# A change to a kernel

A Trainium2 kernel in Tile for eight cores. Each change is traced through the code before it is run; then its result is given, and at the end why.

## The inputs

From the reference program:

~~~python
D_MODEL = 1024
BATCH = 1
SEQ = 512
DEPTH = 1
EPS = 1e-6
ROPE_THETA = 10000.0
NEG_INF = -1e30
SWA_HEADS = 8
SWA_KV_HEADS = 2
SWA_GROUP = SWA_HEADS // SWA_KV_HEADS
SWA_HEAD_DIM = 64
SWA_WINDOW = 128
SWA_BLOCK = 128
MLA_HEADS = 8
MLA_Q_RANK = 256
MLA_KV_RANK = 128
MLA_NOPE_DIM = 64
MLA_ROPE_DIM = 32
MLA_V_DIM = 64
MLA_QK_DIM = MLA_NOPE_DIM + MLA_ROPE_DIM
MLA_Q_BLOCK = 128
SWA_WIDTH = SWA_HEADS * SWA_HEAD_DIM
MLA_WIDTH = MLA_HEADS * MLA_V_DIM
MIX_WIDTH = SWA_WIDTH + MLA_WIDTH
IN_SIZES = (SWA_HEADS * SWA_HEAD_DIM,
            SWA_KV_HEADS * SWA_HEAD_DIM,
            SWA_KV_HEADS * SWA_HEAD_DIM,
            MLA_Q_RANK,
            MLA_KV_RANK,
            MLA_ROPE_DIM)
IN_WIDTH = int(sum(IN_SIZES))
IN_SPLITS = tuple(int(v) for v in np.cumsum(IN_SIZES)[:-1])
PEER_HEADS = 8
PEER_N_KEYS = 128
PEER_EXPERTS = PEER_N_KEYS * PEER_N_KEYS
PEER_QUERY_DIM = 256
PEER_HALF_DIM = PEER_QUERY_DIM // 2
PEER_TOPK = 16
PEER_TOKEN_BLOCK = 128
def setup_float32(seed: int = 0) -> dict:
    key = jax.random.key(0)
    ks = jax.random.split(key, 20)
    f32 = jnp.float32
    nrm = lambda k, shape, s: jax.random.normal(k, shape, f32) * s
    L, D = DEPTH, D_MODEL
    return {
        "x": nrm(ks[0], (BATCH, SEQ, D), 1.0),
        "c": nrm(ks[1], (BATCH, D), 1.0),
        "w_ada": nrm(ks[2], (L, D, N_MOD * D), D ** -0.5),
        "b_ada": nrm(ks[3], (L, N_MOD * D), 0.01),
        "w_in": nrm(ks[4], (L, D, IN_WIDTH), D ** -0.5),
        "swa_sink": nrm(ks[5], (L, SWA_HEADS), 0.5),
        "mla_q_norm": 1.0 + nrm(ks[6], (L, MLA_Q_RANK), 0.02),
        "w_mla_q_up": nrm(ks[7], (L, MLA_Q_RANK, MLA_HEADS * MLA_QK_DIM), MLA_Q_RANK ** -0.5),
        "mla_kv_norm": 1.0 + nrm(ks[8], (L, MLA_KV_RANK), 0.02),
        "w_mla_kv_up": nrm(ks[9], (L, MLA_KV_RANK, MLA_HEADS * (MLA_NOPE_DIM + MLA_V_DIM)), MLA_KV_RANK ** -0.5),
        "out_norm_swa": 1.0 + nrm(ks[10], (L, SWA_WIDTH), 0.02),
        "out_norm_mla": 1.0 + nrm(ks[11], (L, MLA_WIDTH), 0.02),
        "w_out": nrm(ks[12], (L, MIX_WIDTH, D), MIX_WIDTH ** -0.5),
        "w_peer_query": nrm(ks[13], (L, D, PEER_HEADS * PEER_QUERY_DIM), D ** -0.5),
        "peer_sub_keys": nrm(ks[14], (L, PEER_HEADS, 2, PEER_N_KEYS, PEER_HALF_DIM), PEER_HALF_DIM ** -0.5),
        "peer_expert_u": nrm(ks[15], (L, PEER_EXPERTS, D), D ** -0.5),
        "peer_expert_v": nrm(ks[16], (L, PEER_EXPERTS, D), PEER_HEADS ** -0.5),
        "final_norm": 1.0 + nrm(ks[17], (D,), 0.02),
    }
def setup_float32(seed=0):
    import zlib
    import numpy as np
    out = dict(_drawn_inputs(seed))
    spreads = {}
    factors = {'b_ada': 2.931,
     'swa_sink': 8.0,
     'mla_q_norm': 8.0,
     'mla_kv_norm': 4.85,
     'out_norm_swa': 68.386,
     'out_norm_mla': 72.682,
     'final_norm': 24.993,
     'w_peer_query': 4.53,
     'peer_sub_keys': 4.682,
     'peer_expert_u': 5.101,
     'peer_expert_v': 4.53}
    for name, (base, spread) in spreads.items():
        noise = np.random.default_rng([zlib.crc32(name.encode()), seed]).standard_normal(out[name].shape)
        drawn = base * np.exp(spread * noise) if base else spread * noise
        out[name] = __import__('jax').numpy.asarray(drawn.astype(out[name].dtype))
    for name, factor in factors.items():
        out[name] = (out[name] * factor).astype(out[name].dtype)
    return out
def setup_inputs():
    return {k: jnp.asarray(v).astype(jnp.bfloat16) for k, v in setup_float32(0).items()}
~~~

## The kernel

This version passes the check below. Parts that the changes do not touch are left out, as marked.

~~~python
import ml_dtypes
import numpy as np
import concourse.bass as bass
import concourse.tile as tile
from concourse import mybir
F32, F16, BF16, U32 = mybir.dt.float32, mybir.dt.float16, mybir.dt.bfloat16, mybir.dt.uint32
ACT = mybir.ActivationFunctionType
OP = mybir.AluOpType
AX = mybir.AxisListType
GROUPS = [list(range(8))]
EPS = 1e-6
def input_shard_spec():
    cores = ("core_a", "core_b", "hbm")
    return {
        "w_ada": (None, None, cores),
# ... lines 16 to 28 left out
def constants():
# ... lines 30 to 40 left out
    return dict(
# ... lines 42 to 44 left out
        f16=np.concatenate([np.eye(128), sel, np.tile(np.arange(16), (128, 1)), rot], 1).astype(np.float16),
    )
def kernel(tc, ins, outs):
    nc = tc.nc
    pid = nc.partition_id()
    out = outs[0]
    K = {k: nc.inline_tensor(v, name="table_" + k) for k, v in constants().items()}
    def exchange(dst, src, kind, pattern, stream=None):
        with tc.collective(replica_groups=GROUPS, shared_outs=[dst], sems=1, stream=stream) as cc:
            (recv,) = cc.sems
            inc = cc.remote_dma_broadcast_einops(dst, src, remote_sem=recv, **{kind: pattern})
            cc.wait_inc(recv, inc, acquire=[dst])
    def rstd(out_ap, sum_ap, n):
        p = out_ap.shape[0]
        nc.scalar.activation(out_ap, sum_ap, ACT.Ln, bias=epsc[0:p, :], scale=1.0 / n)
        nc.scalar.activation(out_ap, out_ap, ACT.Exp, scale=-0.5)
    with tc.sbuf_pool(name="const", bufs=1) as cp, tc.psum_pool(name="ps", bufs=6) as pp, tc.psum_pool(
        name="pt", bufs=2
    ) as ptp, tc.sbuf_pool(name="stage", bufs=8) as sp:
        uT = cp.tile([128, 8, 2048], BF16, name="uT")
        wq = cp.tile([128, 8, 256], BF16, name="wq")
        keysT = cp.tile([128, 2, 128], BF16, name="keysT")
        ident = cp.tile([128, 128], F32, name="ident")
        cb = cp.tile([128, 512], BF16, name="cb")
        cf = cp.tile([128, 288], F16, name="cf")
        onesb = cp.tile([128, 128], BF16, name="onesb")
        mod = cp.tile([128, 6, 8], F32, name="mod")
# ... lines 72 to 77 stand in the diff
        h2T = [cp.tile([128, 8, 32], F16, name=f"h2T{g}") for g in range(2)]
        modall = cp.tile([48, 128], F32, name="modall")
        latall = cp.tile([128, 8, 256], F16, name="latall")
        oalls = [cp.tile([128, 8, 32], F16, name=f"oall{g}") for g in range(2)]
        h2all = [cp.tile([128, 8, 256], F16, name=f"h2all{g}") for g in range(2)]
        recvs = [cp.tile([128, 3, 32], F16, name=f"recv{g}") for g in range(2)]
        grs = [cp.tile([128, 8, 16, 32], F16, name=f"gr{g}") for g in range(2)]
        prs = [cp.tile([128, 512], F16, name=f"pr{n}") for n in range(3)]
        actg = [cp.tile([128, 16, 8, 32], F16, name="actg0")]
        scores = [cp.tile([128, 4, 128], F32, name="scores")]
        ijgs = [cp.tile([128, 3, 2, 16], F16, name=f"ijg{g}") for g in range(2)]
        iotaC = cp.tile([128, 128, 16], F16, name="iotaC")
        yalls = [cp.tile([128, 1024], BF16, name=f"yall{n}") for n in range(2)]
        def after(tile_elem, event_elem):
# ... lines 92 to 98 stand in the diff
            crow = ep.tile([8, 128], BF16, name="crow")
            bada = ep.tile([6, 128], BF16, name="bada")
            xo = ep.tile([64, 1024], BF16, name="xo")
            wqup = ep.tile([128, 2, 128], BF16, name="wqup")
            wkv = ep.tile([128, 128], BF16, name="wkv")
            sink = ep.tile([128, 1], BF16, name="sink")
            w_out = ep.tile([128, 8, 1024], BF16, name="w_out")
            wa = [sp.tile([128, 2, 768], BF16, name="stage") for _ in range(4)]
            order = tc.manual_schedule(
                engines={
                    mybir.EngineType.PE,
                    mybir.EngineType.Activation,
                    mybir.EngineType.DVE,
                    mybir.EngineType.SP,
                    mybir.EngineType.Pool,
                }
# ... lines 115 to 146 stand in the diff
            crowf = ep.tile([8, 128], F32, name="rowf")
            nc.vector.tensor_copy(crowf[:], crow[:])
            ccol_p = pp.tile([128, 512], F32, name="ps")
            nc.tensor.transpose(ccol_p[:, 0:8], crowf[:], ident[0:8, 0:8])
            ccol = ep.tile([128, 8], F32, name="ccol")
            nc.vector.tensor_copy(ccol[:], ccol_p[:, 0:8])
            cact = ep.tile([128, 8], F16, name="cact")
            sg = ep.tile([128, 8], F32, name="sg")
            nc.scalar.activation(sg[:], ccol[:], ACT.Exp, scale=-1.0)
            nc.vector.tensor_scalar(sg[:], sg[:], 1.0, None, OP.add)
            nc.vector.reciprocal(sg[:], sg[:])
            nc.vector.tensor_tensor(cact[:], sg[:], ccol[:], OP.mult)
            mod_p = pp.tile([128, 512], F32, name="ps")
            for k in range(8):
                for m in range(6):
                    nc.tensor.matmul(
                        mod_p[:, m : m + 1],
                        lhsT=wa[k // 2][:, k % 2, 128 * m : 128 * m + 128],
                        rhs=cact[:, k : k + 1],
                        start=(k == 0 and m == 0),
                        stop=(k == 7),
                        skip_group_check=True,
                    )
            modc = ep.tile([128, 6], F32, name="modc")
            nc.vector.tensor_copy(modc[:], mod_p[:, 0:6])
            modr_p = pp.tile([128, 512], F32, name="ps")
            nc.tensor.transpose(modr_p[0:6, 0:128], modc[:], ident[:])
# ... lines 174 to 181 stand in the diff
            for i in range(7):
# ... lines 183 to 188 stand in the diff
            nc.sync.dma_start(out=sink[:], in_=ins["swa_sink"][0:1, :].to_broadcast([128, 1]))
            for t in range(4):
                nc.sync.dma_start(
                    out=xo[16 * t : 16 * t + 16, :], in_=ins["x"][0, bass.ds(pid * 16 + 128 * t, 16), :]
                )
            raws = []
            def load_u(q, event):
                raw = sp.tile([128, 2, 1024], BF16, name="stage")
                if event is not None:
                    after(raw[0:1, 0, 0:1], event)
                nc.sync.dma_start(
                    out=raw[:],
                    in_=ins["peer_expert_u"][0, 256 * q : 256 * q + 256, :].rearrange("(e p) d -> p e d", p=128),
                )
                raws.append(raw)
            load_u(0, None)
            ss = ep.tile([128, 4], F32, name="ss")
            rs = ep.tile([128, 4], F32, name="rs")
            hT = ep.tile([128, 8, 512], F16, name="x")
            def square(t):
                if t % 2 == 0:
                    nc.scalar.activation(xn[:, t, :], x[:, t, :], ACT.Square, accum_out=ss[:, t : t + 1])
                else:
                    nc.vector.scalar_tensor_tensor(
                        xn[:, t, :], x[:, t, :], 1.0, x[:, t, :], OP.mult, OP.mult, accum_out=ss[:, t : t + 1]
                    )
            def norm(t):
                rstd(rs[:, t : t + 1], ss[:, t : t + 1], 1024)
                nc.vector.tensor_scalar(xn[:, t, :], x[:, t, :], rs[:, t : t + 1], None, OP.mult)
            def turn_x(t):
                for k in range(8):
                    nc.tensor.transpose(
                        xt_p[k // 2][:, k % 2, 128 * t : 128 * t + 128], xn[:, t, 128 * k : 128 * k + 128], ident16
                    )
            cols_p = pp.tile([128, 512], F32, name="ps")
            nc.tensor.transpose(cols_p[:, 0:11], rowf[:], ident[0:11, 0:11])
# ... lines 225 to 254 stand in the diff
                        hT[:, k, :], xt_p[k // 2][:, k % 2, :], sc1[:, k : k + 1], mod[:, 0, k : k + 1], OP.mult, OP.add
                    )
                else:
                    nc.scalar.activation(
                        hT[:, k, :],
                        xt_p[k // 2][:, k % 2, :],
                        ACT.Identity,
# ... lines 262 to 270 stand in the diff
            kT, qT, kvn = (qks[:, a, :] for a in range(3))
            qTa, kTa = qks[0:64, 4, :], qks[0:64, 5, :]
            pq = pp.tile([128, 512], F32, name="ps")
# ... lines 274 to 288 stand in the diff
                        skip_group_check=True,
                    )
# ... lines 291 to 298 stand in the diff
            )
            kr = ep.tile([128, 4, 16], F16, name="kr")
            nc.vector.tensor_tensor(
                kr[64:128],
                lat_p[64:128, 3, :].rearrange("p (t f) -> p t f", t=4),
                ropet[64:128, 2, :].rearrange("p (t f) -> p t f", t=4)[:, :, bass.ds(pid * 16, 16)],
                OP.mult,
            )
# ... lines 307 to 320 stand in the diff
                lats[:, 1:3, :], latg[:, 1:3, :], latr[:, 1:2, :].to_broadcast([128, 2, 64]), OP.mult
            )
            exchange(latall[:], lats[:].rearrange("p a b -> p (a b)"), "repeat", "R p f -> S p R f", stream="lat")
            lat = latall[:].rearrange("p r (a t f) -> p a t r f", a=4, t=4)
            def load_keys():
                nc.sync.dma_start(out=wq[:], in_=ins["w_peer_query"][0].rearrange("(k p) n -> p k n", p=128))
                nc.sync.dma_start(out=keys[:], in_=ins["peer_sub_keys"][0, 0].rearrange("a n d -> n a d"))
            keys = ep.tile([128, 2, 128], BF16, name="keys")
            sent = lats[0:1, 2, 0:1]
            load_u(1, sent)
            load_u(2, None)
            def load_w_out(pieces):
                for q, ab in pieces:
                    nc.sync.dma_start(
                        out=w_out[64 * ab : 64 * ab + 64, 4 * q : 4 * q + 4, :],
                        in_=ins["w_out"][0, 512 * ab + 256 * q : 512 * ab + 256 * q + 256, :].rearrange(
# ... lines 337 to 344 stand in the diff
                if et is None:
                    return None
                p = ptp.tile([128, 8, 128], BF16, name="pt")
                for k in range(8):
                    nc.tensor.transpose(p[:, k, :], raws[et // 2][:, et % 2, 128 * k : 128 * k + 128], identb)
                return p, uT[:, :, 128 * et : 128 * et + 128]
            def fill_out(job, by="a"):
                if job is None:
                    return
                p, dst = job
                if by == "b":
                    nc.scalar.copy(dst[:, 0:4], p[:, 0:4])
                    nc.vector.tensor_copy(dst[:, 4:8], p[:, 4:8])
                elif by == "d":
                    nc.vector.tensor_copy(dst, p[:])
                else:
                    nc.scalar.copy(dst, p[:])
            def fillers(n, by="a"):
                for i in range(n):
# ... lines 364 to 370 stand in the diff
            nc.tensor.matmul(p[:], lhsT=rot16, rhs=qk[:], start=True, stop=True)
            rb = ep.tile([128, 512], F16, name="tmp", bufs=3)
# ... lines 373 to 390 stand in the diff
            nc.vector.tensor_scalar(sinkf[:, 1:2], sink[:], 8.0, None, OP.mult)
            scB = 96.0 ** -0.5
            vB = ep.tile([128, 4, 64], F16, name="vB")
            class Half:
                pass
            def begin(g):
                h = Half()
                h.g = g
                h.stat = ep.tile([128, 12, 2], F32, name="stat", bufs=2)
                h.PB = ep.tile([128, 2, 512], F16, name="PB", bufs=2)
# ... lines 401 to 403 left out
                h.oT = ep.tile([128, 8, 2, 16], F16, name="oT", bufs=2)
# ... lines 405 to 410 left out
            def scores_a(h):
                h.sA = []
                for i in range(2):
                    n = 2 * h.g + i
                    lo, w = h.spans[i]
                    p = pp.tile([128, 512], F32, name="ps")
# ... lines 417 to 425 left out
                    for m, (col, mk) in enumerate(masks):
# ... lines 427 to 429 left out
                            rhs=maskb[:, mk : mk + 128],
                            start=False,
                            stop=(m == len(masks) - 1),
                            skip_group_check=True,
                        )
                    h.sA.append(p)
            def max_a(h):
                for i in range(2):
                    m, nm = (h.stat[:, a, i : i + 1] for a in (4, 5))
# ... lines 439 to 452 stand in the diff
                for i in range(2):
                    w = h.spans[i][1]
                    nc.vector.tensor_scalar(
                        h.PA[:, i, 0:w], h.PA[:, i, 0:w], h.stat[:, 7, i : i + 1], None, OP.mult
                    )
            def turn_a(h):
                p = pp.tile([128, 2, 384], F16, name="ps")
                for i in range(2):
                    w = h.spans[i][1]
# ... lines 462 to 469 left out
            def out_a(h):
                oa = pp.tile([128, 512], F32, name="ps")
                for i in range(2):
                    lo, w = h.spans[i]
                    for j in range(w // 128):
                        nc.tensor.matmul(
                            oa[0:64, 128 * i : 128 * i + 128],
                            lhsT=vA[:, lo + j, :],
                            rhs=h.PAT[:, i, 128 * j : 128 * j + 128],
                            start=(j == 0),
                            stop=(j == w // 128 - 1),
                        )
                nc.scalar.copy(h.oT[0:64], tok(oa[0:64, 0:256]))
            def scores_b(h):
                h.sB = []
                for i in range(2):
                    t = 2 * h.g + i
                    p = pp.tile([128, 512], F32, name="ps")
# ... lines 488 to 491 left out
            def softmax_b(h):
                for i in range(2):
                    m, nm, z = (h.stat[:, a, i : i + 1] for a in range(3))
                    p = h.sB[i]
                    nc.vector.reduce_max(m, p[:], AX.X)
                    nc.vector.tensor_scalar(nm, m, -scB, None, OP.mult)
                    nc.scalar.activation(h.PB[:, i, :], p[:], ACT.Exp, bias=nm, scale=scB, accum_out=z)
            def scale_b(h):
                for i in range(2):
                    nc.vector.reciprocal(h.stat[:, 3, i : i + 1], h.stat[:, 2, i : i + 1])
                    nc.vector.tensor_scalar(h.PB[:, i, :], h.PB[:, i, :], h.stat[:, 3, i : i + 1], None, OP.mult)
            def turn_b(h):
                ps = [pp.tile([128, 2, 256], F16, name="ps") for _ in range(2)]
                for j2 in range(2):
                    for i in range(2):
                        for j in range(2):
                            c = 128 * (2 * j2 + j)
                            nc.tensor.transpose(
                                ps[j2][:, j, 128 * i : 128 * i + 128], h.PB[:, i, c : c + 128], ident16
                            )
                nc.scalar.copy(h.PBT[:, 0:2, :], ps[0][:])
                nc.vector.tensor_copy(h.PBT[:, 2:4, :], ps[1][:])
            def out_b(h):
                ob = pp.tile([128, 512], F32, name="ps")
# ... lines 516 to 519 left out
                nc.vector.tensor_copy(h.oT[64:128], tok(ob[64:128, 0:256]))
                exchange(
                    oalls[h.g][:], h.oT[:].rearrange("p s t f -> p s (t f)"), "rearrange", "R P S F -> S P R F",
                    stream="heads",
                )
            bc = lambda a: a.unsqueeze(2).to_broadcast([128, 8, 32])
            bm = lambda a: a.unsqueeze(1).to_broadcast([128, 8, 32])
            def mix(h, meanwhile=lambda: None):
                oall = oalls[h.g]
                og = ep.tile([128, 8, 32], F16, name="og", bufs=2)
                osq = ep.tile([128, 8, 32], BF16, name="osq", bufs=2)
                nc.scalar.activation(osq[:], oall[:], ACT.Square)
                meanwhile()
                nc.vector.tensor_tensor(og[:], oall[:], bc(gmix), OP.mult)
                p = pp.tile([128, 512], F32, name="ps")
                for r in range(8):
                    nc.tensor.matmul(p[:, 0:32], lhsT=halfb, rhs=osq[:, r, :], start=(r == 0), stop=(r == 7))
                mr = ep.tile([128, 32], F32, name="mr", bufs=2)
                rstd(mr[:], p[:, 0:32], 512)
                h.og, h.mr = og, mr
            def mix_end(h):
                h.mixT = ep.tile([128, 8, 32], F16, name="mixT", bufs=2)
                nc.vector.tensor_tensor(h.mixT[:], h.og[:], bm(h.mr[:]), OP.mult)
            def residual(h):
                xg = x2T[:, :, 32 * h.g : 32 * h.g + 32]
                xf = ep.tile([128, 8, 32], F32, name="xf")
                xp = pp.tile([128, 8, 32], F32, name="ps")
                for n in range(8):
                    for r in range(8):
                        nc.tensor.matmul(
                            xp[:, n, :],
                            lhsT=w_out[:, r, 128 * n : 128 * n + 128],
# ... lines 552 to 555 left out
                nc.vector.tensor_tensor(xf[:], xp[:], bc(mod[:, 2, :]), OP.mult)
                nc.vector.tensor_tensor(xg, xf[:], xoT[:, :, 32 * h.g : 32 * h.g + 32], OP.add)
            def second_norm(h, meanwhile=lambda: None):
                xg = x2T[:, :, 32 * h.g : 32 * h.g + 32]
                xsq = ep.tile([128, 8, 32], BF16, name="xsq", bufs=2)
                nc.scalar.activation(xsq[:], xg, ACT.Square)
                x2s = ep.tile([128, 8, 32], F32, name="x2s")
                nc.vector.tensor_tensor(x2s[:], xg, bc(sc2[:]), OP.mult)
                p = pp.tile([128, 512], F32, name="ps")
                for n in range(8):
                    nc.tensor.matmul(p[:, 0:32], lhsT=onesb[:], rhs=xsq[:, n, :], start=(n == 0), stop=(n == 7))
                r2 = ep.tile([128, 32], F32, name="r2", bufs=2)
                rstd(r2[:], p[:, 0:32], 1024)
                meanwhile()
                nc.vector.tensor_tensor(x2s[:], x2s[:], bm(r2[:]), OP.mult)
                nc.vector.tensor_tensor(h2T[h.g][:], x2s[:], bc(mod[:, 3, :]), OP.add)
                exchange(
                    h2all[h.g][:],
                    h2T[h.g][:].rearrange("p a b -> p (a b)"),
                    "repeat",
                    "R p f -> S p R f",
                    stream="h2",
                )
# ... lines 579 to 585 left out
            def queries_mm(g):
                held[g] = [pp.tile([128, 512], F32, name="ps") for _ in range(2)]
# ... lines 588 to 596 left out
            def queries_a(g, pool):
                qh = pool.tile([128, 2, 256], F16, **spare(pool, "qh"))
                for a in range(2):
                    nc.scalar.copy(
# ... lines 601 to 604 left out
            def queries_b(g):
                qh = held[g]
                p = pp.tile([128, 4, 128], F32, name="ps")
# ... lines 608 to 616 left out
                nc.scalar.copy(scores[g][:], p[:])
# ... lines 618 to 632 left out
            def find(g, pool):
# ... lines 634 to 642 left out
                nc.vector.tensor_tensor(
                    cand[:],
                    vals[:, 0:2, :].unsqueeze(3).to_broadcast([128, 2, 16, 16]),
                    vals[:, 2:4, :].unsqueeze(2).to_broadcast([128, 2, 16, 16]),
# ... lines 647 to 661 left out
                nc.vector.tensor_tensor(e[:], best[:], best[:, :, 0:1].to_broadcast([128, 2, 16]), OP.subtract)
                nc.scalar.activation(e[:], e[:], ACT.Tanh, scale=0.5)
                pq = pool.tile([128, 4, 16], U32, name="pq")
                nc.vector.tensor_scalar(pq[:, 0:2, :], pos[:], 4, None, OP.logical_shift_right)
                nc.vector.tensor_scalar(pq[:, 2:4, :], pos[:], 15, None, OP.bitwise_and)
                pqf = pool.tile([128, 4, 16], F16, name="pqf")
                nc.vector.tensor_copy(pqf[:], pq[:])
                yield
                eq = pool.tile([128, 4, 16, 16], F16, **spare(pool, "eq"))
                wide = lambda a: a.to_broadcast([128, 4, 16, 16])
# ... lines 672 to 677 left out
                nc.vector.tensor_scalar(em[:], e[:], -1.0, 1.0, OP.mult, OP.add)
                nc.vector.tensor_tensor(eq[:], eq[:], wide(idxf[:].unsqueeze(2)), OP.mult)
# ... lines 680 to 686 left out
                nc.vector.scalar_tensor_tensor(e[:], e[:], 1.0, em[:], OP.add, OP.mult)
                nc.vector.tensor_reduce(z[:, :, 0], e[:], AX.X, OP.add)
                nc.vector.reciprocal(z[:], z[:])
                nc.vector.tensor_tensor(ijg[:, 2], e[:], z[:].to_broadcast([128, 2, 16]), OP.mult)
# ... lines 691 to 696 left out
            def act_mm(g, j, meanwhile=lambda: None):
                p = pp.tile([128, 2, 256], F32, name="ps")
# ... lines 699 to 712 left out
                nc.scalar.activation(
                    actg[g][:, 2 * j : 2 * j + 2].rearrange("p i a b -> p (i a b)"),
                    parts.pop((g, j))[:].rearrange("p a b -> p (a b)"),
                    ACT.Gelu,
                )
            def act(g, j):
                act_mm(g, j)
                act_gelu(g, j)
            h0, h1 = begin(0), begin(1)
            t4 = lambda a: a.rearrange("p (t r f) -> p t r f", t=4, r=8)
# ... lines 723 to 728 stand in the diff
            nc.vector.tensor_tensor(qT, p[:], ropet[:, 2, :], OP.mult)
            nc.scalar.copy(kT[0:64, :], pk[0:64, :])
# ... lines 731 to 776 stand in the diff
            out_a(h1)
            out_b(h1)
            p = ptp.tile([128, 4, 128], BF16, name="pt")
            for a in range(2):
                nc.tensor.transpose(p[:, a, :], keys[:, a, :], identb)
            nc.scalar.copy(keysT[:], p[:, 0:2, :])
            fillers(2, "b")
            queries_mm(0)
            mix(h1, lambda: queries_a(0, ep))
            act_mm(0, 0, lambda: queries_b(0))
            mix_end(h1)
            residual(h1)
            act_mm(0, 1)
            found = find(0, ep)
            step(found, 2)
            second_norm(h1, lambda: step(found, 6))
            v = []
            for q in range(8):
                v.append(sp.tile([128, 2, 1024], BF16, name="stage"))
                if q == 0:
                    after(v[0][0:1, 0, 0:1], h2T[1][0:1, 0, 0:1])
                nc.sync.dma_start(
                    out=v[q][:],
                    in_=ins["peer_expert_v"][0, 256 * q : 256 * q + 256, :].rearrange("(e p) d -> p e d", p=128),
                )
            fillers(1)
            act_gelu(0, 0)
            act_gelu(0, 1)
            act(0, 2)
            fillers(1)
            scores.append(cp.tile([128, 4, 128], F32, name="scores"))
            act(0, 3)
            queries_mm(1)
            queries_a(1, ep)
            step(found, 24)
            fillers(1)
            act(0, 4)
            queries_b(1)
            step(found)
        with tc.sbuf_pool(name="late", bufs=1, reuse_waits="tile") as lp:
            fn_b = lp.tile([16, 1024], BF16, name="fn_b")
            nc.sync.dma_start(out=fn_b[:], in_=ins["final_norm"][:].unsqueeze(0).to_broadcast([16, 1024]))
            def send_slots(g):
                p = pp.tile([128, 3, 2, 128], F16, name="ps")
# ... lines 821 to 824 left out
                for a in range(3):
                    nc.scalar.copy(
# ... lines 827 to 836 left out
            def onehots(g):
                recv, pairs = recvs[g], []
                for t in range(2):
                    A = lp.tile([128, 128, 16], F16, name="A", bufs=2)
                    B = lp.tile([128, 128, 16], F16, name="B", bufs=2)
                    col = lambda a: recv[:, a, 16 * t : 16 * t + 16].unsqueeze(1).to_broadcast([128, 128, 16])
                    nc.vector.tensor_tensor(A[:], iotaC[:], col(0), OP.is_equal)
                    (nc.gpsimd if t > g else nc.vector).tensor_tensor(A[:], A[:], col(2), OP.mult)
# ... lines 845 to 847 left out
            def gates(g, pairs):
                gs = lp.tile([128, 128, 32], F16, name="gs")
                for t, (A, B) in enumerate(pairs):
                    for c4 in range(4):
# ... lines 852 to 855 left out
                        c0 = 16 * t + 4 * c4
                        nc.scalar.copy(gs[:, :, c0 : c0 + 4].rearrange("p i c -> p c i"), p[:])
# ... lines 858 to 870 left out
            for b in range(2):
                p = ptp.tile([128, 512], F32, name="pt")
                for a in range(4):
                    nc.tensor.matmul(
                        p[:, 128 * a : 128 * a + 128],
                        lhsT=gf16[:, 4 * b + a : 4 * b + a + 1].to_broadcast([128, 128]),
# ... lines 877 to 880 left out
                nc.scalar.copy(gf[:, 512 * b : 512 * b + 512], p[:])
            fillers(1)
# ... lines 883 to 885 left out
            fillers(1)
# ... lines 887 to 901 left out
            def weigh(ct):
                g, h = ct // 2, ct % 2
                W = lp.tile([128, 16, 8, 16], F16, name="W", bufs=2)
                for ih in range(2):
                    sl = slice(8 * ih, 8 * ih + 8)
                    nc.vector.tensor_tensor(
# ... lines 908 to 910 left out
                        OP.mult,
# ... lines 912 to 915 left out
            def values(ct, lo, n, meanwhile=lambda: None):
                sl = slice(lo, lo + n)
                pa = pp.tile([128, 512], F32, name="ps")
# ... lines 919 to 930 left out
                nc.vector.tensor_tensor(po[:, 0:n], pa[:, 0:n], gf[:, sl], OP.mult)
                exchange(pr, po[:, 0:n], "rearrange", "R (S p) f -> S (R p) f", stream="sum")
                prs_[ct, lo] = pr
            def total(ct, part, lo, n, last=False):
                sl = slice(lo, lo + n)
# ... lines 936 to 952 left out
                else:
                    nc.vector.tensor_tensor(ys_[ct][:, sl], ys[0:16, 0:n], fn_b[:, sl], OP.mult)
            def finish(ct, parts, lo):
# ... lines 956 to 963 left out
                nc.scalar.activation(yo[:, 0:lo], y[:, 0:lo], ACT.Copy, scale=fs[:, 4:5])
                nc.vector.scalar_tensor_tensor(
                    yo[:, lo:1024], raw_[ct][0:16, 0 : 1024 - lo], fs[:, 4:5], fn_b[:, lo:1024], OP.mult, OP.mult
# ... lines 967 to 1009 left out
~~~

## The check

Each version is built for the chip and then run in the instruction-level simulator with its race detector on. The run must end, and the outputs must be finite and agree with the reference within bounds. A version can fail by a data race, a semaphore race, a deadlock, NaN or inf, wrong values, a read of memory that it has not written, or a refusal by the build. The simulator fills memory that was never written with NaN and refuses most reads of bytes that still belong to an earlier tile. Tile gives a tile its slot at its first write; tiles of one tag take their slots in the order in which the code first writes them, while other ready work may be reordered; a deadlock over slots is found when the kernel is built. The race detector takes semaphore waits and drains, with what follows from them, as order. Queue order serves between TensorE's matmuls and transposes, except in the row-tile case below; on another engine it does not order a compute instruction's write after an earlier compute instruction's read, whatever the distance. It also counts as data races, when nothing orders them, two engines on one PSUM bank and 32-partition quadrant, reads included; two matmuls from different row tiles of one tiling mode into one bank and quadrant; and two Pool instructions in which different Q7 cores both read or both write the same 16 partitions, the cores being counted from each operand's start partition. A wait on an engine's compute instruction covers its earlier compute instructions. Most reads of SBUF or PSUM bytes last written under another tensor's name are refused, padding included.

## Change 1, to the kernel above

~~~diff
--- before.py
+++ after.py
@@ -72,6 +72,7 @@
         x2T = cp.tile([128, 8, 64], F16, name="x2T")
         gf16 = cp.tile([128, 8], F16, name="gf16")
         epsc = cp.tile([128, 1], F32, name="epsc")
+        meanb = cp.tile([128, 2], BF16, name="meanb")
         nc.vector.memset(epsc[:], EPS)
         identb, maskb, halfb = cb[:, 0:128], cb[:, 128:384], cb[:, 384:512]
         ident16, sel16, iota16, rot16 = cf[:, 0:128], cf[:, 128:144], cf[:, 144:160], cf[:, 160:288]
@@ -92,7 +93,8 @@
             nc.vector.tensor_copy(tile_elem, event_elem)
         with tc.sbuf_pool(name="early", bufs=1) as ep:
             x = ep.tile([128, 4, 1024], BF16, name="x")
-            wt = [ep.tile([128, 4, 896], BF16, name=f"wt{q}") for q in range(2)]
+            wl = ep.tile([128, 8, 448], BF16, name="wl")
+            wqkv = ep.tile([128, 8, 192], BF16, name="wqkv")
             xn = ep.tile([128, 4, 1024], F16, name="xn")
             ropet = ep.tile([128, 3, 512], F16, name="ropet")
             rows = ep.tile([11, 128], BF16, name="rows")
@@ -115,32 +117,33 @@
             )
             order.__enter__()
             w_in = ins["w_in"][0]
+            for q in range(4):
+                nc.sync.dma_start(
+                    out=wa[q][:],
+                    in_=ins["w_ada"][0, 256 * q : 256 * q + 256, :].rearrange("(k p) n -> p k n", p=128),
+                )
             nc.scalar.dma_start(out=crow[:], in_=ins["c"][0].rearrange("(a p) -> a p", p=128))
             nc.scalar.dma_start(out=ident[:], in_=K["f32"][:, :])
             nc.scalar.dma_start(out=bada[:], in_=ins["b_ada"][0].rearrange("(a p) -> a p", p=128))
+            nc.sync.dma_start(out=cf[:], in_=K["f16"][:, :])
+            for t in range(4):
+                nc.sync.dma_start(out=x[:, t, :], in_=ins["x"][0, 128 * t : 128 * t + 128, :])
             nc.scalar.dma_start(out=rows[0:8, 0:64], in_=ins["out_norm_swa"][0].rearrange("(a p) -> a p", p=64))
             nc.scalar.dma_start(out=rows[0:8, 64:128], in_=ins["out_norm_mla"][0].rearrange("(a p) -> a p", p=64))
             nc.scalar.dma_start(out=rows[8:9, :], in_=ins["mla_kv_norm"][0].rearrange("(a p) -> a p", p=128))
             nc.scalar.dma_start(out=rows[9:11, :], in_=ins["mla_q_norm"][0].rearrange("(a p) -> a p", p=128))
-            for q in range(4):
+            kvh = (pid // 4) * 64
+            def load_w_in(dst, c0, n, ks=slice(0, 8)):
                 nc.sync.dma_start(
-                    out=wa[q][:],
-                    in_=ins["w_ada"][0, 256 * q : 256 * q + 256, :].rearrange("(k p) n -> p k n", p=128),
-                )
-            nc.sync.dma_start(out=cf[:], in_=K["f16"][:, :])
-            for t in range(4):
-                nc.sync.dma_start(out=x[:, t, :], in_=ins["x"][0, 128 * t : 128 * t + 128, :])
-            def load_w_in(q):
-                nc.sync.dma_start(
-                    out=wt[q][:, :, 192:864],
-                    in_=w_in[512 * q : 512 * q + 512, 512:1184].rearrange("(k p) n -> p k n", p=128),
-                )
-                nc.sync.dma_start(
-                    out=wt[q][:, :, 0:64],
-                    in_=w_in[512 * q : 512 * q + 512, bass.ds(pid * 64, 64)].rearrange("(k p) n -> p k n", p=128),
+                    out=dst[:, ks],
+                    in_=w_in[128 * ks.start : 128 * ks.stop, bass.ds(c0, n)].rearrange("(k p) n -> p k n", p=128),
                 )
             nc.scalar.preload_act_table_set("natural_log_exp_and_others")
+            lats = ep.tile([128, 4, 64], F16, name="lats")
             nc.gpsimd.memset(onesb[:], 1.0)
+            nc.gpsimd.memset(lats[:], 0.0)
+            nc.gpsimd.memset(meanb[:, 0:1], 1.0 / 128)
+            nc.gpsimd.memset(meanb[:, 1:2], 1.0 / 256)
             nc.gpsimd.iota(
                 iotaC[:], [[1, 128], [0, 16]], base=0, channel_multiplier=0, allow_small_or_imprecise_dtypes=True
             )
@@ -174,8 +177,8 @@
             modr = ep.tile([6, 128], F32, name="modr")
             nc.vector.tensor_tensor(modr[:], modr_p[0:6, 0:128], bada[:], OP.add)
             for q in range(2):
-                after(wt[q][0:1, 0, 192:193], modr[0:1, 0:1])
-                load_w_in(q)
+                after(wl[0:1, 4 * q, 0:1], modr[0:1, 0:1])
+                load_w_in(wl[:, :, 0:416], 768, 416, slice(4 * q, 4 * q + 4))
             rowf = ep.tile([11, 128], F32, name="rowf")
             nc.vector.tensor_copy(rowf[:], rows[:])
             warm_p = pp.tile([128, 512], F32, name="ps")
@@ -183,6 +186,9 @@
                 nc.tensor.matmul(warm_p[:], lhsT=wa[0][:, 0, 0:128], rhs=wa[i % 4][:, 1, 0:512], start=True, stop=True)
             exchange(modall[:], modr[:], "repeat", "R p f -> S (R p) f")
             nc.sync.dma_start(out=ropet[:], in_=K["rope"][:, :].rearrange("p (a b) -> p a b", a=3))
+            load_w_in(wqkv[:, :, 0:64], pid * 64, 64)
+            load_w_in(wqkv[:, :, 64:128], kvh + 512, 64)
+            load_w_in(wqkv[:, :, 128:192], kvh + 640, 64)
             nc.sync.dma_start(out=cb[:], in_=K["b16"][:, :])
             nc.sync.dma_start(out=wqup[:, :, 0:96], in_=ins["w_mla_q_up"][0].rearrange("(k p) n -> p k n", p=128))
             nc.sync.dma_start(out=wkv[:], in_=ins["w_mla_kv_up"][0])
@@ -225,30 +231,26 @@
             square(0)
             square(1)
             norm(0)
+            square(2)
+            square(3)
+            norm(1)
             cols = ep.tile([128, 11], F32, name="cols")
             nc.vector.tensor_copy(cols[:], cols_p[:, 0:11])
             gmix, gl = cols[:, 0:8], cols[:, 8:11]
-            square(2)
-            square(3)
-            norm(1)
-            norm(2)
             modt_p = pp.tile([128, 512], F32, name="ps")
             nc.tensor.transpose(modt_p[:, 0:48], modall[:], ident[0:48, 0:48])
+            norm(2)
             nc.vector.tensor_copy(mod[:].rearrange("p a b -> p (a b)"), modt_p[:, 0:48])
+            norm(3)
             sc1 = ep.tile([128, 8], F32, name="sc1")
             nc.vector.tensor_scalar(sc1[:], mod[:, 1, :], 1.0, None, OP.add)
             sc2 = ep.tile([128, 8], F32, name="sc2")
             nc.vector.tensor_scalar(sc2[:], mod[:, 4, :], 1.0, None, OP.add)
-            norm(3)
             xt_p = [pp.tile([128, 2, 512], F16, name="ps") for _ in range(4)]
             for t in range(4):
                 turn_x(t)
-            kvh = (pid // 4) * 64
-            def head_columns(w):
-                nc.gpsimd.tensor_scalar(w[:, :, 864:880], w[:, :, 848:864], -1.0, None, OP.mult)
-                nc.gpsimd.tensor_copy(w[:, :, 880:896], w[:, :, 832:848])
-                nc.vector.tensor_copy(w[:, :, 64:128], w[:, :, bass.ds(kvh + 192, 64)])
-                nc.vector.tensor_copy(w[:, :, 128:192], w[:, :, bass.ds(kvh + 320, 64)])
+            nc.gpsimd.tensor_scalar(wl[:, :, 416:432], wl[:, :, 400:416], -1.0, None, OP.mult)
+            nc.gpsimd.tensor_copy(wl[:, :, 432:448], wl[:, :, 384:400])
             for k in (0, 2, 1, 3, 6, 4, 7, 5):
                 if k in (0, 1, 4, 5, 6):
                     nc.vector.tensor_scalar(
@@ -262,9 +264,6 @@
                         bias=mod[:, 0, k : k + 1],
                         scale=sc1[:, k : k + 1],
                     )
-                if k == 0:
-                    head_columns(wt[0])
-            head_columns(wt[1])
             nc.gpsimd.tensor_scalar(wqup[:, :, 96:112], wqup[:, :, 80:96], -1.0, None, OP.mult)
             nc.gpsimd.tensor_copy(wqup[:, :, 112:128], wqup[:, :, 64:80])
             qks = ep.tile([128, 6, 512], F16, name="xn")
@@ -274,15 +273,15 @@
             def proj_qk(ks):
                 for k in ks:
                     nc.tensor.matmul(
-                        pq[:], lhsT=wt[k // 4][:, k % 4, 0:128], rhs=hT[:, k, :], start=(k == 0), stop=(k == 7)
+                        pq[:], lhsT=wqkv[:, k, 0:128], rhs=hT[:, k, :], start=(k == 0), stop=(k == 7)
                     )
             lat_p = pp.tile([128, 4, 64], F32, name="ps")
             own = hT[:].rearrange("p k (t f) -> p k t f", t=4)[:, :, :, bass.ds(pid * 16, 16)]
             for n, k in enumerate((0, 1, 2, 3, 6, 4, 7, 5)):
-                for a, c0 in enumerate((704, 448, 576, 768)):
+                for a, c0 in enumerate((256, 0, 128, 320)):
                     nc.tensor.matmul(
                         lat_p[:, a, :].rearrange("p (t f) -> p t f", t=4),
-                        lhsT=wt[k // 4][:, k % 4, c0 : c0 + 128],
+                        lhsT=wl[:, k, c0 : c0 + 128],
                         rhs=own[:, k],
                         start=(n == 0 and a == 0),
                         stop=(n == 7),
@@ -291,8 +290,6 @@
             latsq = ep.tile([128, 3, 64], BF16, name="latsq")
             latg = ep.tile([128, 3, 64], F16, name="latg")
             latr = ep.tile([128, 2, 64], F32, name="rowf")
-            lats = ep.tile([128, 4, 64], F16, name="lats")
-            nc.gpsimd.memset(lats[:], 0.0)
             nc.scalar.activation(latsq[:], lat_p[:, 0:3, :], ACT.Square)
             nc.vector.tensor_tensor(
                 latg[:], lat_p[:, 0:3, :], gl.unsqueeze(2).to_broadcast([128, 3, 64]), OP.mult
@@ -307,14 +304,19 @@
             nc.vector.tensor_tensor(
                 lats[64:96, 3, :].rearrange("p (t f) -> p t f", t=4), kr[64:96], kr[96:128], OP.add
             )
-            proj_qk(range(3))
+            proj_qk(range(2))
             pl = pp.tile([128, 2, 64], F32, name="ps")
-            nc.tensor.matmul(pl[:, 0, :], lhsT=onesb[:], rhs=latsq[:, 0, :], start=True, stop=True)
+            nc.tensor.matmul(pl[:, 0, :], lhsT=meanb[:, 0:1].to_broadcast([128, 128]), rhs=latsq[:, 0, :], start=True, stop=True)
             for a in (1, 2):
-                nc.tensor.matmul(pl[:, 1, :], lhsT=onesb[:], rhs=latsq[:, a, :], start=(a == 1), stop=(a == 2))
-            proj_qk(range(3, 8))
-            for a, n in ((0, 128), (1, 256)):
-                nc.scalar.activation(latr[:, a, :], pl[:, a, :], ACT.Ln, bias=epsc[:], scale=1.0 / n)
+                nc.tensor.matmul(
+                    pl[:, 1, :],
+                    lhsT=meanb[:, 1:2].to_broadcast([128, 128]),
+                    rhs=latsq[:, a, :],
+                    start=(a == 1),
+                    stop=(a == 2),
+                )
+            proj_qk(range(2, 8))
+            nc.scalar.activation(latr[:], pl[:], ACT.Ln, bias=epsc[:])
             nc.scalar.activation(latr[:], latr[:], ACT.Exp, scale=-0.5)
             nc.vector.tensor_tensor(lats[:, 0, :], latg[:, 0, :], latr[:, 0, :], OP.mult)
             nc.vector.tensor_tensor(
@@ -337,8 +339,7 @@
                             "(r d) n -> d r n", d=64
                         ),
                     )
-            load_w_out(((0, 0), (0, 1), (1, 0)))
-            load_u(3, None)
+            load_w_out(((0, 0), (0, 1), (1, 0), (1, 1)))
             fill = iter(range(16))
             def fill_pe():
                 et = next(fill, None)
@@ -364,7 +365,17 @@
                     fill_out(fill_pe(), by[i % len(by)])
             qk = ep.tile([128, 512], F16, name="tmp", bufs=3)
             nc.scalar.copy(qk[:], pq[:])
-            fillers(1)
+            vA = ep.tile([128, 4, 64], F16, name="vA")
+            pv = pp.tile([128, 512], F32, name="ps")
+            for t in range(4):
+                for k in range(8):
+                    nc.tensor.matmul(
+                        pv[:, 64 * t : 64 * t + 64],
+                        lhsT=hT[:, k, 128 * t : 128 * t + 128],
+                        rhs=wqkv[:, k, 128:192],
+                        start=(k == 0),
+                        stop=(k == 7),
+                    )
             ra = ep.tile([128, 512], F16, name="tmp", bufs=3)
             nc.vector.tensor_tensor(ra[:], qk[:], ropet[:, 0, :], OP.mult)
             p = pp.tile([128, 512], F32, name="ps")
@@ -373,18 +384,8 @@
             nc.vector.tensor_tensor(rb[:], p[:], ropet[:, 1, :], OP.mult)
             nc.vector.tensor_tensor(qTa, ra[0:64, :], rb[0:64, :], OP.add)
             nc.vector.tensor_tensor(kTa, ra[64:128, :], rb[64:128, :], OP.add)
-            vA = ep.tile([128, 4, 64], F16, name="vA")
-            p = pp.tile([128, 512], F32, name="ps")
-            for t in range(4):
-                for k in range(8):
-                    nc.tensor.matmul(
-                        p[:, 64 * t : 64 * t + 64],
-                        lhsT=hT[:, k, 128 * t : 128 * t + 128],
-                        rhs=wt[k // 4][:, k % 4, 128:192],
-                        start=(k == 0),
-                        stop=(k == 7),
-                    )
-            nc.scalar.copy(vA[:], p[:, 0:256].rearrange("p (a b) -> p a b", a=4))
+            fillers(1)
+            nc.scalar.copy(vA[:], pv[:, 0:256].rearrange("p (a b) -> p a b", a=4))
             nc.scalar.copy(gf16[:], mod[:, 5, :])
             sinkf = ep.tile([128, 2], F32, name="sinkf")
             nc.vector.tensor_copy(sinkf[:, 0:1], sink[:])
@@ -439,14 +440,16 @@
                     nc.vector.reduce_max(m, h.sA[i][:, 0 : h.spans[i][1]], AX.X)
                     nc.vector.tensor_scalar(nm, m, sinkf[:, 1:2], -0.125, OP.max, OP.mult)
             def exp_a(h, i):
-                nm, z, rz, es = (h.stat[:, a, i : i + 1] for a in range(5, 9))
+                nm, z = (h.stat[:, a, i : i + 1] for a in range(5, 7))
                 w = h.spans[i][1]
                 nc.scalar.activation(h.PA[:, i, 0:w], h.sA[i][:, 0:w], ACT.Exp, bias=nm, scale=0.125, accum_out=z)
-                nc.scalar.activation(es, sinkf[:, 0:1], ACT.Exp, bias=nm)
+            def exp_sink(h):
+                nc.scalar.activation(h.stat[:, 8, :], h.stat[:, 5, :], ACT.Exp, bias=sinkf[:, 0:1])
             def softmax_a(h):
                 max_a(h)
                 for i in range(2):
                     exp_a(h, i)
+                exp_sink(h)
             def scale_a(h):
                 nc.vector.tensor_tensor(h.stat[:, 6, :], h.stat[:, 6, :], h.stat[:, 8, :], OP.add)
                 nc.vector.reciprocal(h.stat[:, 7, :], h.stat[:, 6, :])
@@ -723,6 +726,7 @@
             p = pp.tile([128, 512], F32, name="ps")
             for a in range(2):
                 nc.tensor.matmul(t4(p[:]), lhsT=wqup[:, a, :], rhs=lat[:, 1 + a], start=(a == 0), stop=(a == 1))
+            nc.scalar.copy(t4(kvn), lat[:, 0])
             pk = pp.tile([128, 512], F32, name="ps")
             nc.tensor.matmul(t4(pk[0:64, :]), lhsT=wkv[:, 0:64], rhs=lat[:, 0], start=True, stop=True)
             scores_a(h0)
@@ -731,46 +735,47 @@
             nc.vector.tensor_tensor(qT[64:96, :], qT[64:96, :], qT[96:128, :], OP.add)
             nc.gpsimd.tensor_copy(t4(kT[64:96, :]), lat[64:96, 3])
             max_a(h0)
-            exp_a(h0, 0)
-            exp_a(h0, 1)
-            nc.scalar.copy(t4(kvn), lat[:, 0])
             scores_b(h0)
             p = pp.tile([128, 512], F32, name="ps")
             for t in range(4):
                 nc.tensor.matmul(
                     p[:, 64 * t : 64 * t + 64], lhsT=kvn[:, 128 * t : 128 * t + 128], rhs=wkv[:, 64:128], start=True, stop=True
                 )
+            exp_a(h0, 0)
+            exp_a(h0, 1)
+            softmax_b(h0)
+            exp_sink(h0)
             nc.scalar.copy(vB[:], p[:, 0:256].rearrange("p (a b) -> p a b", a=4))
-            softmax_b(h0)
-            fillers(1)
+            job = fill_pe()
             xoT = ep.tile([128, 8, 64], BF16, name="xo")
             xo_p = ptp.tile([128, 8, 64], BF16, name="pt")
             for k in range(8):
                 nc.tensor.transpose(xo_p[:, k, :], xo[:, 128 * k : 128 * k + 128], identb[0:64, 0:64])
+            fill_out(job)
             scale_a(h0)
             scale_b(h0)
             turn_a(h0)
             turn_b(h0)
+            out_a(h0)
             nc.scalar.copy(xoT[:], xo_p[:])
-            out_a(h0)
             out_b(h0)
-            sent = h0.oT[64:65, 0, 0, 0:1]
-            after(w_out[64:65, 4, 0:1], sent)
-            load_w_out(((1, 1),))
+            load_u(3, h0.oT[64:65, 0, 0, 0:1])
             load_keys()
-            for q in range(4, 8):
-                load_u(q, None)
-            fillers(4, "dada")
-            job = fill_pe()
+            load_u(4, None)
+            fillers(2, "da")
             scores_a(h1)
             scores_b(h1)
-            mix(h0, lambda: fill_out(job))
+            mix(h0)
             softmax_a(h1)
             mix_end(h0)
             softmax_b(h1)
+            fillers(1, "d")
             residual(h0)
             scale_a(h1)
-            second_norm(h0, lambda: scale_b(h1))
+            second_norm(h0)
+            for q in range(5, 8):
+                load_u(q, h2T[0][0:1, 0, 0:1])
+            scale_b(h1)
             fillers(2)
             turn_a(h1)
             turn_b(h1)
~~~

### Trace

1. The diff in order.
 - New `meanb` [128,2] BF16 in `cp`.
 - `wt` (two × 7168 B) becomes `wl` [128,8,448] (7168 B) and `wqkv` [128,8,192] (3072 B).
 - DMA order changes, `load_w_in` is rewritten, and the `lats` and `meanb` memsets go to Pool early.
 - `wl` is loaded in two halves behind `after`, and three `wqkv` DMAs use `pid` and `kvh`.
 - The norms are reordered and `head_columns` is replaced by two Pool ops on `wl`.
 - New lhsT columns for `pq` and `lat_p`; `pl` uses `meanb`, with one `Ln` for both parts.
 - `load_u(3)` moves later, and w_out piece (1,1) moves earlier.
 - The `vA` projection moves up into `pv`.
 - `exp_sink` is split out of `exp_a`.
 - In the h0/h1 sequence, `load_u` calls, `fillers` and `job` are redistributed.

2. Do the `wl` columns address the right weights? Offsets in `w_in` are q-heads 0, k 512, v 640, MLA q 768, MLA kv 1024, rope 1152, end 1184. `load_w_in(wl[:, :, 0:416], 768, 416, ...)` puts MLA q at 0:256, kv at 256:384 and rope at 384:416. Pool then writes 416:432 = −(400:416) and 432:448 = 384:400. The old 704, 448, 576, 768 minus 448 give 256, 0, 128, 320, which are the new values. Every column of `wl` is written: q=0 covers k 0–3, q=1 covers k 4–7, and the Pool ops cover 416:448. Both Pool operands start at partition 0, so each Q7 core keeps its own 16 partitions.

3. Does `wqkv` hold q, k, v? `pid*64`, `kvh+512` and `kvh+640` fill 0:64, 64:128 and 128:192 for all eight k. For pid 7, kvh = 64, so k is 576:640 and v is 704:768, in bounds. `proj_qk` reads 0:128 and the `pv` loop reads 128:192, all written.

4. Is `meanb` a legal lhsT and are the sums right? 1/128 and 1/256 are exact in BF16. A broadcast column as stationary operand has the same form as `gf16[...].to_broadcast([128, 128])`. `pl[:, 0, :]` is complete before the a=1 matmul clears bits, and the Trainium skill's PSUM page says a clear removes bits and not data, so the first group's values remain. `Ln(pl + eps)` equals the old `Ln(sum/n + eps)`. Both halves of `pl` are written before `activation(latr[:], pl[:], ...)`.

5. Does `exp_sink` keep its value? It computes Exp(stat[5] + sinkf[0]), where the old line gave Exp(sinkf[0] + nm). Row 5 comes from `max_a`, row 8 is written before `scale_a` reads it in both halves, and `sinkf` is written before `begin`. The value is unchanged.

6. PSUM slots, `ps` with 6. Through h0: the `qT` tile, `pk`, sA0, sA1, sB0, sB1, then the `vB` tile. The seventh waits for `qT`'s DVE read or `pk`'s ACT copy, both issued earlier and independent of `vB`. `turn_a` and `turn_b` need slots freed by the `exp_a` and `softmax_b` Exps, which depend only on scores already issued. For `pt` with 2 slots: et 0, `job`, `xo_p`; `xo_p` waits for et 0's copy, earlier on ACT. No cycle appears.

7. Stage slots: four `wa`, then u0–u3, make 8. u4–u7 take the `wa` slots, whose last readers are the warm matmuls. `load_u(3, h0.oT[64:65, ...])` copies one element on DVE with one input, and `load_u(q, h2T[0][...])` follows `second_norm(h0)`, which wrote it. The raws list is long enough at each call: et 2–4 need raws[1..2], and et 7, 8 need raws[3] and raws[4], appended before.

8. Does every u tile still get transposed? `fill = iter(range(16))`, and each `fill_pe` consumes one `et`; `fill_out`, given its result, is the only printed writer of `uT[:, :, 128*et : 128*et+128]`.
 - Before: 1 after `qk`, 1 after `softmax_b(h0)`, 4 with "dada", 1 `job`, 2 after `second_norm(h0)`, 2 with "b", then 1, 1, 1, and 1, 1 in the late part. Sum 16.
 - After: 1 after `kTa`, 1 `job`, 2 with "da", 1 with "d", 2 after `scale_b(h1)`, 2 with "b", 1, 1, 1, then 1, 1. Sum 14.
 The running values are et 0; 1; 2, 3; 4; 5, 6; 7, 8; 9; 10; 11; 12; 13. The old count met the constant 16 exactly; the new one is two short.

9. Can another line make up the two? The early removals are 1+1+4+1 = 7 and the additions are 1+1+2+1 = 5. `mix(h0)` no longer carries a fill. The printed late part has two `fillers(1)`. The lines after each (883–885 and 887–901) are left out, so a further call cannot be excluded there, but on the printed lines et 14 and 15 are never produced.

10. Consequence. `raws[7]` is loaded but never transposed. `uT[:, :, 1792:2048]` receives no write; `uT` is allocated once in `cp`, so no other tile gives it these bytes. `actg[0]` has 16 expert blocks, filled by `act_gelu(g, j)` two at a time, so j = 7 covers blocks 14 and 15. The operand lines of `act_mm` are left out; with 2048 local experts and the `v` loads of eight 256-row pieces, those two blocks are needed. Their matmul would read `uT` columns never written, which the simulator fills with NaN.

11. Would an earlier read hit a gap? Up to `act(0, 4)`, blocks 0–9 are needed and et 0–11 are done, so early acts are covered. The gap appears in the late part only. A slot deadlock does not follow: `raws[7]` with no reader is released after its DMA.

12. Weighing. The weights, norm scaling, sink, slots and events close. What remains is the filler count, 14 against 16, which is certain on every schedule if the left-out late lines add no fill. The first effect is the matmul reading unwritten `uT` columns. The forecast is a read of never-written memory.

Verdict before the run: it reads memory that it has not written, or goes out of bounds (chance of passing: 15 in 100).

### Result

The version read memory that it had not written, or went out of bounds.

~~~text
concourse.bass_interp.WorkerFailure: Worker process crashed during simulation: 1 (exit code 1), 2 (exit code 1), 3 (exit code 1), 4 (exit code 1), 5 (exit code 1), 6 (exit code 1), 7 (exit code 1), 8 (exit code 1)
Worker 1 raised RuntimeError: Attempt to read data for sbuf tensor uT_113 (id: 6) accessed memory that's uninitialized
(The other workers' errors are in this exception's `raised`, and on stderr.)
~~~

## Trying a fix

Steps 8 and 10 found this fault: worker 1's uninitialized `uT_113` is `uT`, with 14 fills where 16 blocks need them. A repair must supply two fills early enough for the late readers; `fillers(2, "da")`, formerly four, restores the old counts before `v` and before the late pool.

~~~diff
--- before.py
+++ after.py
@@ -763,5 +763,5 @@
             load_keys()
             load_u(4, None)
-            fillers(2, "da")
+            fillers(4, "dada")
             scores_a(h1)
             scores_b(h1)
~~~

The fills become 1+1+4+1+2+2+1+1+1+1+1 = 16, with 11 before `v` and 14 before the late pool, as in the passing kernel. The four calls take et 2 to 5 from `raws[1]` and `raws[2]`, already loaded; later calls find their `raws` entries too. Each `pt` tile is copied before its slot is needed again. The remaining risk is a second fault hidden in the reordered halves or left-out late lines, which looks small. Chance of passing: 90 in 100.

The patched version passed the check.

The run confirms that sixteen draws satisfy the check; the patched version was not run on a chip. The patch cures the fault, since all sixteen blocks of `uT` are written. It gives up the change's cut of that call from four fills to two. Extra draws at `fillers(2, "b")` would serve as well by the count, untested. That the readers are "late" rests on left-out lines.

## Why change 1 failed

The rule, that most reads of unwritten memory are refused, this one of `uT` included, comes from the message and the stated check; the missing writes come from the code. Before the change the draws from `fill = iter(range(16))` met its length exactly, and that equality alone protected the last blocks. The reader is likely an `act_mm` matmul, whose operand lines are left out. A chip would be harmed too: by the code, two expert blocks would be computed from whatever SBUF held (not run).

The trace in hindsight. Step 8 decided it, and its count holds. One remark in step 6 is wrong without effect: with six `ps` slots, `turn_a` can take the slot that the ACT copy of `pk` frees and `turn_b` those that `exp_a` frees, so neither needs the Exps of `softmax_b` for a slot; no cycle follows either way. Steps 9 and 10 rested on left-out lines, namely whether a further filler stands in the late part and what `act_mm` reads. The first result settles that no left-out line made up the missing draws before the refused read and that `uT` is read where unwritten. It also settles that the build found no slot deadlock, as steps 6 and 11 expected. The pass of the patched version shows that no second fault was hidden behind the first under this check.

To carry over. When calls that each draw one item from a shared iterator are moved or dropped, recount the draws over the whole kernel against the iterator's length, here 16, because each draw short of that length leaves one block of the target unwritten; draws beyond it do nothing here, since `fill_pe` then returns `None`. Each block must also be drawn before its reader.
